# A change to a kernel

A Trainium2 kernel in raw Bass. Each change is traced through the code before it is run; then its result is given, and at the end why.

## The inputs

From the reference program:

~~~python
D_MODEL = 1024
BATCH = 1
SEQ = 512
DEPTH = 1
DEC_BATCH = 1
DEC_SEQ = 64
PAST_LEN = 512
CHUNK = 64
Q_BLOCK = 128
EPS = 1e-6
R_HEADS = 4
R_DK = 128
R_DV = 2 * R_DK
ROPE_BASE = 10000.0
D_HEADS = 4
D_DH = 128
D_DV = 2 * D_DH
R_QK_W = R_HEADS * R_DK
R_V_W = R_HEADS * R_DV
D_QK_W = D_HEADS * 2 * D_DH
D_V_W = D_HEADS * D_DV
SPLITS = (R_QK_W, R_QK_W, R_V_W, R_V_W, D_QK_W, D_QK_W, D_V_W, D_MODEL, D_MODEL)
SPLIT_POINTS = tuple(int(s) for s in np.cumsum(SPLITS)[:-1])
IN_W = int(sum(SPLITS))
N_GROUPS = 4
EXP_PER_GROUP = 4
N_EXPERTS = N_GROUPS * EXP_PER_GROUP
TOP_K = 2
D_FF = 512
kernel_name = "hybrid_retention_diffattn_hmoe_stream_step"
F32 = jnp.float32
_drawn_inputs = setup_inputs
def setup_inputs(seed: int = 0) -> dict:
    key = jax.random.key(seed)
    ks = jax.random.split(key, 32)
    nrm = lambda k, shape, scale: jax.random.normal(k, shape, F32) * scale
    gain = lambda k, shape: 1.0 + 0.02 * jax.random.normal(k, shape, F32)
    L = DEPTH
    return {
        "x_prompt": nrm(ks[0], (BATCH, SEQ, D_MODEL), 1.0),
        "x_sample": nrm(ks[1], (DEC_BATCH, DEC_SEQ, D_MODEL), 1.0),
        "cache_k": nrm(ks[2], (L, DEC_BATCH, PAST_LEN, D_HEADS, 2 * D_DH), 1.0),
        "cache_v": nrm(ks[3], (L, DEC_BATCH, PAST_LEN, D_HEADS, D_DV), 1.0),
        "state_ret": nrm(ks[4], (L, DEC_BATCH, R_HEADS, R_DK, R_DV), 1.0),
        "g_mix": gain(ks[5], (L, D_MODEL)),
        "w_in": nrm(ks[6], (L, D_MODEL, IN_W), D_MODEL ** -0.5),
        "g_q": gain(ks[7], (L, D_DH)),
        "g_k": gain(ks[8], (L, D_DH)),
        "lambda_q1": nrm(ks[9], (L, D_DH), 0.1),
        "lambda_k1": nrm(ks[10], (L, D_DH), 0.1),
        "lambda_q2": nrm(ks[11], (L, D_DH), 0.1),
        "lambda_k2": nrm(ks[12], (L, D_DH), 0.1),
        "g_ret": gain(ks[13], (L, R_DV)),
        "w_ret_o": nrm(ks[14], (L, R_V_W, D_MODEL), R_V_W ** -0.5),
        "g_sub": gain(ks[15], (L, D_DV)),
        "w_diff_o": nrm(ks[16], (L, D_V_W, D_MODEL), D_V_W ** -0.5),
        "w_out": nrm(ks[17], (L, D_MODEL, D_MODEL), D_MODEL ** -0.5),
        "g_ffn": gain(ks[18], (L, D_MODEL)),
        "w_group": nrm(ks[19], (L, D_MODEL, N_GROUPS), D_MODEL ** -0.5),
        "b_group": nrm(ks[20], (L, N_GROUPS), 0.01),
        "w_expert": nrm(ks[21], (L, D_MODEL, N_EXPERTS), D_MODEL ** -0.5),
        "b_expert": nrm(ks[22], (L, N_EXPERTS), 0.01),
        "w_gate": nrm(ks[23], (L, N_EXPERTS, D_MODEL, D_FF), D_MODEL ** -0.5),
        "w_up": nrm(ks[24], (L, N_EXPERTS, D_MODEL, D_FF), D_MODEL ** -0.5),
        "w_down": nrm(ks[25], (L, N_EXPERTS, D_FF, D_MODEL), D_FF ** -0.5),
    }
def setup_inputs(seed=0):
    import zlib
    import numpy as np
    out = dict(_drawn_inputs(seed))
    spreads = {}
    factors = {'g_k': 2.703,
     'g_ret': 2.899,
     'g_sub': 7.526,
     'b_group': 18.273,
     'b_expert': 16.227,
     'g_ffn': 3.097}
    for name, (base, spread) in spreads.items():
        noise = np.random.default_rng([zlib.crc32(name.encode()), seed]).standard_normal(out[name].shape)
        drawn = base * np.exp(spread * noise) if base else spread * noise
        out[name] = __import__('jax').numpy.asarray(drawn.astype(out[name].dtype))
    for name, factor in factors.items():
        out[name] = (out[name] * factor).astype(out[name].dtype)
    return out
~~~

## The kernel

This version passes the check below. Parts that the changes do not touch are left out, as marked.

~~~python
import math
import numpy as np
import concourse.bass as bass
from concourse import mybir
P = 128
D_MODEL = 1024
PROMPT = 512
SAMPLE = 64
PAST = 512
CHUNK = 64
TT = 5
PT = PROMPT // P
# ... lines 13 to 19 left out
KC = D_MODEL // P
COLS = 512
# ... lines 22 to 24 left out
XW = D_MODEL + 32
# ... lines 26 to 30 left out
BLK = 2048
WR = 4
RAW, SPL = 12, 8
IN_CHUNKS = IN_W // COLS
OUT_CHUNKS = 3 * D_MODEL // COLS
CHUNKS = IN_CHUNKS + OUT_CHUNKS
PURE = 8
BPC = D_MODEL * COLS // P // BLK
N0 = CHUNKS * BPC
# ... lines 40 to 45 left out
BLOCK = 32
STRIPS = P // BLOCK
TURNED = 16 * STRIPS * TT
# ... lines 49 to 53 left out
SECTION = [("k", 4096, 0), ("k", 4608, 512), ("q", 3072, 0), ("q", 3584, 512), ("rq", 0, 0), ("rk", 512, 0),
           ("v", 5120, 0), ("v", 5632, 512), ("rv", 1024, 0), ("rv", 1536, 512), ("gd", 7168, 0), ("gd", 7680, 512),
           ("rg", 2048, 0), ("rg", 2560, 512), ("gr", 6144, 0), ("gr", 6656, 512)]
DVE_CHUNKS = [c for c, (kind, _, _) in enumerate(SECTION) if kind in ("k", "q", "rq", "rk")]
GAMMA = [1.0 - 2.0 ** (-5.0 - h) for h in range(H)]
def shape_constants():
# ... lines 60 to 67 left out
    empty[:, :, D_MODEL] = SINK + np.arange(2 * P).reshape(2, P)
# ... lines 69 to 76 left out
    for h, g in enumerate(GAMMA):
# ... lines 78 to 88 left out
        self.eng, self.sem, self.n, self.base = eng, sem, 0, 0
# ... lines 90 to 93 left out
def build(nc, a, o):
# ... lines 95 to 112 left out
    fold = after("fold", [SAMPLE, COLS], f32)
# ... lines 114 to 135 left out
    X = end[0]
    stage_at = [X + 10240, X + 20480, X]
    stage = [at(f"stage{i}", [P, TT, COLS], f32, stage_at[i]) for i in range(3)]
    ring = stage[2]
    x_tok = at("x_tok", [P, TT, D_MODEL], f32, X + 30720)
    xT = at("xT", [P, KC, REAL], f32, X + 10240)
    warm = at("warm", [P, COLS], bf16, X + 51200)
    gmix_col = at("gmix_col", [P, KC], f32, X + 59392)
    sq_x = at("sq_x", [P, D_MODEL], f32, X + 98304)
    rot = at("rot", [P, 4, TT, DK // 2], f32, X + 77312)
    rot_tmp = after("rot_tmp", [P, 4, H, DK // 2], f32)
    sq_tmp = after("sq_tmp", [P, COLS], f32)
    od = at("od", [P, TT, D_MODEL], f32, X + 10240)
    turned = [at("turned0", [P, TT, COLS], f32, X + 30720), at("turned1", [P, TT, COLS], f32, X + 58880)]
# ... lines 150 to 179 left out
    ro = at("ro", [P, TT, D_MODEL], f32, X + 77312)
    gate_at = [X + 45056, X + 58880, X, X + 30720, X + 98304]
    gate = [at(f"gate{i}", [P, TT, COLS], f32, gate_at[i]) for i in range(5)]
    res0 = [at("res00", [P, COLS], f32, X + 53248), at("res01", [P, COLS], f32, X + 67072)]
    gffn = at("gffn", [P, D_MODEL], f32, X + 40960)
    md, x2 = od, ro
    od_turned = [at("od_turned0", [P, D_MODEL], f32, X + 98304), at("od_turned1", [P, D_MODEL], f32, X + 102400)]
    ro_turned = [at("ro_turned0", [P, D_MODEL], f32, X + 69120), at("ro_turned1", [P, D_MODEL], f32, X + 73216)]
# ... lines 188 to 211 left out
    raw_x = [at(f"raw_x{i}", [P, BLK], f32, at_) for i, at_ in enumerate(extra_at)]
    lo_x = [at(f"lo_x{i}", [P, BLK], f32r, at_) for i, at_ in enumerate(extra_at)]
# ... lines 214 to 226 left out
    y_exp0, y_exp1 = at("y_exp0", [P, D_MODEL], f32, X + 53248), at("y_exp1", [P, D_MODEL], f32, S_AT + 32768)
    y_exp = (y_exp0, y_exp1)
    rows_a = at("rows_a", [P, D_MODEL], f32, X + 93696)
# ... lines 230 to 237 left out
    ps = nc.alloc_psum_tensor("ps", [P, 8, COLS], f32)
# ... lines 239 to 241 left out
    zT = {"k": scratch("zT_k", D_MODEL, ROWS), "q": scratch("zT_q", D_MODEL, ROWS),
          "rq": scratch("zT_rq", COLS, ROWS), "rk": scratch("zT_rk", COLS, ROWS)}
    z = {"rk": scratch("z_rk", ROWS, COLS),
         "rv": scratch("z_rv", ROWS, D_MODEL), "rg": scratch("z_rg", ROWS, D_MODEL),
         "gr": scratch("z_gr", ROWS, D_MODEL), "gd": scratch("z_gd", ROWS, D_MODEL),
         "k": o["k_new"], "v": o["v_new"]}
    src_T = [None] + [scratch(f"src_T{s}", TT * D_MODEL, P) for s in (1, 2, 3)]
    x_slots = scratch("x_slots", PAD + 2 * P, XW)
    y_dram = o["y"]
    def tiles(ap, c0, c1, t0=0, t1=TT):
        return ap[t0 * P:t1 * P, c0:c1].rearrange("(t p) c -> p t c", p=P)
    def sem(name):
        return nc.alloc_semaphore(name)
    raw_full = [sem(f"raw_full{s}") for s in range(RAW)]
    hi_ready, lo_ready, blocks_used = sem("hi_ready"), sem("lo_ready"), sem("blocks_used")
    gmix_in, ident_in, gen_in, x_scaled = sem("gmix_in"), sem("ident_in"), sem("gen_in"), sem("x_scaled")
    raw_early, hi_early, lo_early = [sem(f"raw_early{i}") for i in range(3)], sem("hi_early"), sem("lo_early")
# ... lines 259 to 265 stand in the diff
    fold_ready, folded = sem("fold_ready"), sem("folded")
    z_ready, z_evacuated, z_staged = sem("z_ready"), sem("z_evacuated"), sem("z_staged")
    stage_stored = [sem(f"stage_stored{i}") for i in range(3)]
    ring_stored = [sem(f"ring_stored{t}") for t in range(TT)]
    z_turned, turned_stored = sem("z_turned"), [sem("turned_stored0"), sem("turned_stored1")]
    kq_in, lam_loaded = [sem("kq_in0"), sem("kq_in1")], sem("lam_loaded")
    v_in, vc_in = [sem("v_in0"), sem("v_in1")], sem("vc_in")
    vhi_ready, vlo_ready, mix_low = sem("vhi_ready"), sem("vlo_ready"), sem("mix_low")
    tr_ready, tr_evacuated = sem("tr_ready"), sem("tr_evacuated")
    lam_dots, lam_exps = sem("lam_dots"), sem("lam_exps")
    scores_ready, max_ready, exp_ready = sem("scores_ready"), sem("max_ready"), sem("exp_ready")
    mix_ready = sem("mix_ready")
    av_ready, o_squared, o_copied = sem("av_ready"), sem("o_squared"), sem("o_copied")
    rqk_in = [sem("rqk_in0"), sem("rqk_in1")]
    rv_in = [sem("rv_in0"), sem("rv_in1")]
    st_loaded = sem("st_loaded")
    s_ready, s_decayed, kw_ready, qint_ready = sem("s_ready"), sem("s_decayed"), sem("kw_ready"), sem("qint_ready")
# ... lines 283 to 289 stand in the diff
    wrs_ready, x2_squared, x2_rooted = sem("wrs_ready"), sem("x2_squared"), sem("x2_rooted")
    y_init, slots_empty = sem("y_init"), sem("slots_empty")
    logits_ready, top_ready, exps_ready = sem("logits_ready"), sem("top_ready"), sem("exps_ready")
    sel_ready, pos_ready, npass_ready = sem("sel_ready"), sem("pos_ready"), sem("npass_ready")
    row_ready, dispatched, meta_ready = sem("row_ready"), sem("dispatched"), sem("meta_ready")
    x_loaded = [sem("x_loaded0"), sem("x_loaded1")]
    slots_ready, onehot_ready = sem("slots_ready"), sem("onehot_ready")
    sample_kept, rows_a_in = sem("sample_kept"), sem("rows_a_in")
    x_tr, xhi_ready, xlo_ready = sem("x_tr"), sem("xhi_ready"), sem("xlo_ready")
    silu_ready, act_ready = sem("silu_ready"), sem("act_ready")
    a_tr, ahi_ready, alo_ready = sem("a_tr"), sem("ahi_ready"), sem("alo_ready")
    y_evac, y_scattered = sem("y_evac"), [sem("y_scattered0"), sem("y_scattered1")]
    y_half_ready, y_half_landed = sem("y_half_ready"), sem("y_half_landed")
    def chunk_block(n):
        c, half = divmod(n, BPC)
        if c < IN_CHUNKS:
            w, c0 = a["w_in"][0], SECTION[c][1]
        else:
            p, j = divmod(c - IN_CHUNKS, 2)
            w, c0 = a[("w_diff_o", "w_ret_o", "w_out")[p]][0], j * COLS
        return w[half * 512:(half + 1) * 512, c0:c0 + COLS].rearrange("(k p) c -> p k c", p=P)
# ... lines 311 to 334 left out
    def dense_hi(act, n):
        act.wait_ge(raw_full[dense_raw(n)], 16 * (n // WR + 1 if n < LAST else 1))
        if n >= LAST:
            act.wait_ge(p_evacuated, TT * (3 + n - LAST))
        elif n >= WR:
            act.wait_ge(blocks_used, n - WR + 1)
        nc.scalar.copy(hi_slots[dense_hi_at(n)], raw_slots[dense_raw(n)]).then_inc(hi_ready, 1)
    def dense_lo(dve, n):
        dve.wait_ge(hi_ready, n + 1)
        nc.vector.tensor_tensor(lo_slots[dense_raw(n)], raw_slots[dense_raw(n)], hi_slots[dense_hi_at(n)].bitcast(f32),
                                ALU.subtract).then_inc(lo_ready, 1)
# ... lines 346 to 371 left out
    def wait_product(eng, ready, chunks_before, c, t):
        if t < TT - 1:
            eng.wait_ge(ready, (TT - 1) * (c - chunks_before) + t + 1)
        else:
            eng.wait_ge(blocks_used, BPC * (c + 1))
    def out_unit(x, t):
        return TT * x + t if x < 4 else 4 * TT + 2 * ORDER.index(t) + x - 4
    def wait_out(eng, x, t):
# ... lines 380 to 383 left out
        else:
            eng.wait_ge(blocks_used, BPC * (IN_CHUNKS + x + 1))
# ... lines 386 to 392 left out
    small_n = {key: n for n, key in enumerate(mixes)}
# ... lines 394 to 396 left out
    def values_split(h, t):
        return (TT + PT) * h + sum(len(V_TILES[k]) for k in range(t + 1))
# ... lines 399 to 407 left out
    def scores_view(g):
# ... lines 409 to 411 left out
        return psf[:, 2 * COLS:2 * COLS + 2 * (PAST + SAMPLE)].rearrange("p (m c) -> p m c", m=2)
# ... lines 413 to 416 left out
    def first_landed(i):
        n, j = (0, i) if i < 3 else (1, i - 3)
        return raw_full[n] if i in (2, 4) else raw_early[i if i < 3 else i - 1]
    def first_count(i, early, whole):
        return (whole, 1 if i == 2 else 2) if i in (2, 4) else (early, (1, 2, None, 3)[i])
    def first_block(t, i):
        k0, k1 = FIRST_PARTS[i]
        return t[:, k0 // 4, k0 % 4 * COLS:((k1 - 1) % 4 + 1) * COLS]
    def source_column(s, t, half):
        return (ORDER[0] if s == 4 and t == ORDER[PT] and half == 0 else t) * P
    def source_bank(u):
        return 5 + u % 2
    BY_PE = source_unit(3, PT)
    def turned_source(s, t, c0, c1):
# ... lines 431 to 443 stand in the diff
    block = nc.Block()
    block.__enter__()
    @block.sync
    def _(sp):
# ... lines 448 to 453 stand in the diff
                sp.wait_ge(blocks_used, n - WR + 1)
# ... lines 455 to 461 stand in the diff
            if i == 0:
                sp.dma_start(gmix_col[:, :], a["g_mix_col"]).then_inc(gmix_in, 16)
            if i >= 2:
                sp.dma_start(first_block(raw, i).rearrange("p (k c) -> p k c", k=k1 - k0),
                             chunk_block(k0 // 4)[:, k0 % 4:(k1 - 1) % 4 + 1, :]).then_inc(first_landed(i), 16)
        dense_load(2)
# ... lines 468 to 474 stand in the diff
            i = DVE_CHUNKS.index(c)
            kind, _, c0 = SECTION[c]
            sp.wait_ge(z_turned, i + 1)
            for q in range(STRIPS):
                columns = zT[kind][c0:c0 + COLS, :].rearrange("(j a) (t q b) -> q a t j b", a=BLOCK, q=STRIPS, b=BLOCK)
# ... lines 480 to 512 stand in the diff
            g = n - FILL_AT
            if 0 <= g < NG:
                e = EPG * g
                sp.dma_start(x_slots[e * CAP:(e + EPG) * CAP, :].rearrange("(e c) x -> c e x", e=EPG)[0:P, :, :],
                             a["c_empty"][g % 2].unsqueeze(1).to_broadcast([P, EPG, XW])).then_inc(slots_empty, 16)
            elif g == NG:
                both = a["c_empty"].rearrange("s p x -> (s p) x")
                sp.dma_start(x_slots[PAD:PAD + 2 * P, :], both).then_inc(slots_empty, 16)
                sp.dma_start(y_dram[SINK:SINK + 2 * P, :], both[:, 0:D_MODEL]).then_inc(y_init, 16)
        def expert_load(j, i, q, e, kind, part):
            m = expert_block(i, q)
            if j is None and m < RAW:
# ... lines 525 to 533 stand in the diff
                elif m == SPL:
                    sp.wait_ge(y_init, 16 * TT)
                    sp.wait_ge(sample_kept, 16)
                    sp.wait_ge(row_ready, TT)
                    sp.wait_ge(x_loaded[1], 16)
                elif m == SPL + 2:
                    sp.wait_ge(x_loaded[0], 16)
            else:
                sp.wait_ge(blocks_used, number(0 if j is None else j, i, q) - RAW + 1)
            w, e = a[kind][0], EXPERT[e]
            if kind == "w_down":
                src = w[e, part * 256:(part + 1) * 256, :].rearrange("(p k) c -> p k c", p=P)
                dst = raw_of(i, q).rearrange("p (k c) -> p k c", k=2)
            else:
                src = w[e, part * 512:(part + 1) * 512, :].rearrange("(p k) c -> p k c", p=P)
                dst = raw_of(i, q).rearrange("p (k c) -> p k c", k=4)
            sp.dma_start(dst, src).then_inc(full_of(i, q), 16)
        def keep_x2(t):
            sp.wait_ge(p_evacuated, x2_done(t))
            sp.dma_start(y_dram[t * P:(t + 1) * P, :], x2[:, t, :]).then_inc(sample_kept if t == PT else y_init, 16)
        def expert_pass(j):
            for i in range(NE):
                for q, (kind, part) in enumerate((("w_up", 0), ("w_up", 1), ("w_gate", 0), ("w_gate", 1))):
                    expert_load(j, i, q if i else 2 + q, i, kind, part)
                if j is None and i == 0:
# ... lines 559 to 565 left out
        sp.wait_ge(npass_ready, 1)
        passes = sp.value_load(npass[0:1, 0:1], min_val=1, max_val=TT)
        with sp.If(passes > 1):
            with sp.Fori(1, passes) as j:
                expert_pass(j)
        sp.wait_ge(y_half_landed, 16)
        for k in range(2):
            sp.wait_ge(y_scattered[k], 16 * (NE // 2))
    @block.gpsimd
    def _(pool):
        own = Steps(pool, pool_step)
        dma = pool.dma_start
# ... lines 578 to 592 left out
        def load_values(h):
            lo, up = h * DV, (h + 1) * DV
            dma(v_tok[:, h % 2, 0:PT, :], tiles(z["v"], lo, up, 0, PT)).then_inc(v_in[h % 2], 16)
            dma(v_tok[0:SAMPLE, h % 2, PT, :], z["v"][PROMPT:REAL, lo:up]).then_inc(v_in[h % 2], 16)
        def load_cached_values(h):
            dma(vc_tok[:, :, :], a["cache_v"][0, 0, :, h, :].rearrange("(t p) c -> p t c", p=P)).then_inc(vc_in, 16)
        def load_ret_keys(h):
            dma(rqT[h % 2][:, :], zT["rq"][h * DK:(h + 1) * DK, :]).then_inc(rqk_in[h % 2], 16)
            dma(rkT[h % 2][:, :], zT["rk"][h * DK:(h + 1) * DK, :]).then_inc(rqk_in[h % 2], 16)
            dma(rk_tok[:, h % 2, :, :], tiles(z["rk"], h * DK, (h + 1) * DK)).then_inc(rqk_in[h % 2], 16)
        def load_ret_values(h):
            dma(rv_tok[:, h % 2, :, :], tiles(z["rv"], h * DV, (h + 1) * DV)).then_inc(rv_in[h % 2], 16)
        def load_state(h):
            dma(st_in[:, :], a["state_ret"][0, 0, h]).then_inc(st_loaded, 16)
        def store_states(h):
# ... lines 608 to 613 stand in the diff
        def load_residual(t):
            if t == 0:
                for k in range(2):
                    dma(res0[k][:, :], a["x_prompt"][0, 0:P, k * COLS:(k + 1) * COLS]).then_inc(res_in[0], 16)
            elif t < PT:
                dma(rows_out[:, t, 0:D_MODEL], a["x_prompt"][0, t * P:(t + 1) * P, :]).then_inc(res_in[t], 16)
            else:
                dma(rows_out[0:SAMPLE, t, 0:D_MODEL], a["x_sample"][0]).then_inc(res_in[t], 16)
        for c, (kind, _, c0) in enumerate(SECTION[0:PURE]):
            if c == PURE - 1:
                load_keys(1)
                pool.wait_ge(turned_stored[1], 3 * TURNED)
                pool.wait_ge(stage_stored[0], stored(PURE - 2, 0))
                load_values(0)
                load_cached_values(0)
# ... lines 629 to 634 left out
            elif kind in "kv":
                dma(tiles(z[kind], c0, c0 + COLS, 0, PT), stage[c % 3][:, 0:PT, :]).then_inc(stage_stored[c % 3], 16)
                dma(z[kind][PROMPT:REAL, c0:c0 + COLS], stage[c % 3][0:SAMPLE, PT, :])\
                    .then_inc(stage_stored[c % 3], 16)
            else:
                dma(tiles(z[kind], c0, c0 + COLS), stage[c % 3][:, :, :]).then_inc(stage_stored[c % 3], 16)
            if c == 4:
                for n, name in enumerate(("lambda_q1", "lambda_k1", "lambda_q2", "lambda_k2")):
# ... lines 643 to 647 left out
        for u in range(TT * PURE, TT * IN_CHUNKS):
# ... lines 649 to 682 left out
            else:
                r = g - UNITS
                h = r // TT
                if r == 1:
                    pool.wait_ge(av_ready, UNITS)
                    load_state(0)
                    load_ret_values(1)
                if t == PT and h + 2 < H:
                    pool.wait_ge(kw_ready, h + 1)
                    pool.wait_ge(qint_ready, h + 1)
                    pool.wait_ge(s_ready, TT * (h + 1))
                    load_ret_keys(h + 2)
                if t == 0 and h >= 1:
                    pool.wait_ge(state_evacuated, TT * h)
                    load_state(h)
# ... lines 698 to 703 stand in the diff
                    for k in range(TT):
                        pool.wait_ge(ring_stored[k], 16 * (14 - PURE))
                    load_gate("gd", 0, 0)
            kind, _, c0 = SECTION[c]
            pool.wait_ge(z_evacuated, u + 1)
            dma(z[kind][t * P:(t + 1) * P, c0:c0 + COLS], ring[:, t, :]).then_inc(ring_stored[t], 16)
        pool.wait_ge(state_evacuated, UNITS)
        for k in range(TT):
            pool.wait_ge(ring_stored[k], 16 * (14 - PURE))
        load_gate("rg", 1, 3)
        for k in range(TT):
            pool.wait_ge(ring_stored[k], 16 * (IN_CHUNKS - PURE))
        load_gate("rg", 0, 2)
# ... lines 717 to 723 stand in the diff
        pool.wait_ge(src_ready, TT)
        dma(count_up[:, :], a["c_count"]).then_inc(router_in, 16)
# ... lines 726 to 735 stand in the diff
            else:
                pool.wait_ge(src_transposed, 2)
            load_residual(t)
        pool.wait_ge(slots_empty, 16 * (NG + 1))
        for n, t in enumerate(ORDER):
            rows = P if t < PT else SAMPLE
            if n == TT - BY_PRODUCT:
                pool.wait_ge(dispatched, 16 * 2 * n)
                pool.wait_ge(sample_kept, 16)
                dma(rows_a[:, :], x_slots[CAP * EXPERT[0]:CAP * EXPERT[0] + P, 0:D_MODEL]).then_inc(rows_a_in, 16)
            pool.wait_ge(row_ready, n + 1)
            if n == TT - BY_PRODUCT:
                pool.wait_ge(rows_a_in, 16)
            for k in range(2):
# ... lines 750 to 767 left out
        def scatter_half(c, e, landed):
            pool.wait_ge(y_evac, 2 * e + c + 1)
            pool.wait_ge(y_scattered[(NE - 1) % 2], 16 * (e // 2))
            pool.indirect_dma_start(out=y_dram.rearrange("r (c x) -> (r c) x", c=2),
                                    out_offset=bass.IndirectOffsetOnAxis(ap=s_half[:, c:c + 1], axis=0),
                                    in_=y_exp[(NE - 1) % 2][:, c * COLS:(c + 1) * COLS], in_offset=None,
# ... lines 774 to 794 left out
        def last_scatters(j):
            for c, landed in enumerate((y_half_landed, y_scattered[(NE - 1) % 2])):
# ... lines 797 to 815 left out
    def _(act):
# ... lines 817 to 832 left out
            if i == 0:
                act.wait_ge(gmix_in, 16)
            act.wait_ge(xT_in[i], 16)
            for k in range(*FIRST_PARTS[i]):
                nc.scalar.activation(s_hi[:, k, 0:REAL], xT[:, k, :], ACT.Copy, scale=gmix_col[:, k:k + 1])\
                    .then_inc(xThi_ready, 1)
        def source_hi(s, t, halves=(0, 1)):
            rows = P if t < PT else SAMPLE
            for half in halves:
                u = source_unit(s, t) + half
                act.wait_ge(src_transposed, u - BY_PE + 1)
                if len(halves) == 1 and half == 0:
                    act.wait_ge(logits_ready, 1)
                c0 = source_column(s, t, half)
# ... lines 847 to 860 stand in the diff
                                 accum_out=stat[:, 0, t, 0:1]).then_inc(x_squared, 1)
        first_load(0)
        first_load(1)
        act.wait_ge(warm_ready, 1)
        own(nc.scalar.activation(sq_x[:, 0:1], eps[:, 0:1], ACT.Copy))
        tokens_hi(0)
        first_hi(0)
        for i in range(1, len(FIRST_PARTS)):
            first_hi(i)
            tokens_hi(i)
        dense_hi(act, 2)
        dense_hi(act, 3)
        act.wait_ge(x_padded, 1)
        for t in range(TT):
# ... lines 875 to 905 left out
        def evacuate(key, pairs):
            act.wait_ge(tr_ready, small_n[key] + 1)
            for n, (dst, src) in enumerate(pairs):
# ... lines 909 to 935 left out
        def square_x2(t):
            rows = slice(0, P if t < PT else SAMPLE)
            act.wait_ge(p_evacuated, x2_done(t))
            nc.scalar.activation(psf[rows, 3 * COLS:5 * COLS], x2[rows, t, :], ACT.Square,
                                 accum_out=stat[rows, 0, t, 0:1]).then_inc(x2_squared, 1)
        def root_x2(t):
            rows = slice(0, P if t < PT else SAMPLE)
            act.wait_ge(x2_squared, ORDER.index(t) + 1)
            nc.scalar.activation(x2_rms[rows, 0, t:t + 1], stat[rows, 0, t, 0:1], ACT.Sqrt, scale=1.0 / D_MODEL,
# ... lines 945 to 955 left out
        for c in range(PURE):
            kind = SECTION[c][0]
            for t in range(TT):
# ... lines 959 to 962 left out
                if c and t in (1, 2):
                    dense_hi(act, 2 * c + 1 + t)
# ... lines 965 to 977 left out
        for g in range(UNITS):
# ... lines 979 to 989 left out
            if t in (1, 2):
                dense_hi(act, 2 * c + 1 + t)
            evacuate_z(c, t)
            if g >= 2:
                square_o(g - 2)
        for r in range(UNITS):
            h, t = divmod(r, TT)
            c = PURE + H + h
            if r == 0:
                mixed_part(UNITS - 1)
            if t in (1, 2):
                dense_hi(act, 2 * c + 1 + t)
            if r == 2:
                root()
            if r == UNITS - 1:
                open_gate(0)
# ... lines 1006 to 1011 stand in the diff
                square_ro(r - 1)
        square_ro(UNITS - 1)
        loaded_hi(1, PT)
        root()
        def lower_half_of(x):
            wait_out(act, x, PT)
            if x == 0:
                act.wait_ge(z_evacuated, TT * IN_CHUNKS)
            else:
                act.wait_ge(p_evacuated, TT * x if x < 5 else out_unit(4, PT) + 1)
            lower_half(out_unit(x, PT) % 2)
# ... lines 1023 to 1030 stand in the diff
                    dense_hi(act, LAST)
                if x % 2 == 1 and t >= 2:
# ... lines 1033 to 1038 stand in the diff
        source_hi(3, PT)
        for n, t in enumerate(ORDER):
            if n:
                square_x2(ORDER[n - 1])
                source_hi(4, ORDER[n - 1])
                root_x2(ORDER[n - 1])
            if t == PT:
                lower_half_of(4)
                lower_half_of(5)
            if n in (2, 3):
                split_hi(act, 0, 0, n)
            if n == PT:
                source_hi(4, t, (0,))
            if n:
                exps(ORDER[n - 1])
# ... lines 1054 to 1072 left out
        def weigh(j, i, step, q_end):
# ... lines 1074 to 1081 left out
            for c in range(2):
                if i == NE - 1 and c == 1:
                    act.wait_ge(blocks_used, number(j, step, q_end))
                nc.scalar.activation(y_exp[i % 2][:, c * COLS:(c + 1) * COLS], ps[:, (0 if i == NE - 1 else 2) + c, :], ACT.Copy,
# ... lines 1086 to 1130 left out
    def _(dve):
# ... lines 1132 to 1139 left out
            own(v.reciprocal(stat[:, 3, :, :], stat[:, 2, :, :]))
        def source_lo(s, t, halves=(0, 1)):
            for half in halves:
                u = source_unit(s, t) + half
                dve.wait_ge(shi_ready, u + 1)
                ks, rows = slice(4 * half, 4 * half + 4), P if t < PT else SAMPLE
                c0 = source_column(s, t, half)
                hi = s_hi[:, ks, c0:c0 + rows]
                lo = s_lo[:, ks, c0:c0 + rows] if t < PT else s_hi[:, ks, c0 + rows:c0 + 2 * rows]
                v.tensor_tensor(lo, ps[:, source_bank(u), :].rearrange("p (k c) -> p k c", k=4)[:, :, 0:rows],
                                hi.bitcast(f32), ALU.subtract).then_inc(slo_ready, 1)
        def loaded_lo(s, t):
            rows, c0 = P if t < PT else SAMPLE, t * P
            dve.wait_ge(shi_ready, source_unit(s, t) + 2)
            hi = s_hi[:, :, c0:c0 + rows]
# ... lines 1155 to 1164 stand in the diff
            dve.wait_ge(fold_ready, n + 1)
            return v.tensor_tensor(fold[:, :], ps[0:SAMPLE, bank, :], fold[:, :], ALU.add)
        def sum_dense(c):
            sum_halves(z_bank(TT * c + PT), c).then_inc(folded, 1)
        own(v.memset(stat[:, :, :, :], 1.0))
        own(v.memset(eps[:, :], EPS))
        v.memset(warm[:, :], 0.0).then_inc(warm_ready, 1)
        v.memset(x_tok[SAMPLE:P, PT, :], 0.0).then_inc(x_padded, 1)
        def tokens_lo(i):
            for k in range(*FIRST_PARTS[i]):
                dve.wait_ge(xThi_ready, k + 1)
                v.scalar_tensor_tensor(s_lo[:, k, :], xT[:, k, 0:PROMPT], gmix_col[:, k:k + 1],
                                       s_hi[:, k, 0:PROMPT].bitcast(f32), ALU.mult, ALU.subtract)
                v.scalar_tensor_tensor(s_hi[:, k, REAL:ROWS], xT[:, k, PROMPT:REAL], gmix_col[:, k:k + 1],
                                       s_hi[:, k, PROMPT:REAL].bitcast(f32), ALU.mult, ALU.subtract)\
# ... lines 1180 to 1189 left out
        dense_lo(dve, 2)
        dense_lo(dve, 3)
        dve.wait_ge(x_squared, TT)
        ask_root(stat[:, 0, :, :], D_MODEL)
# ... lines 1194 to 1222 left out
        for c, (kind, _, _) in enumerate(SECTION[0:PURE]):
# ... lines 1224 to 1228 left out
            for t in range(TT):
# ... lines 1230 to 1254 left out
                if c and t in (1, 2):
                    dense_lo(dve, 2 * c + 1 + t)
# ... lines 1257 to 1280 left out
        def values_lo(h, t):
            for n, (k, cached) in enumerate(V_TILES[t]):
# ... lines 1283 to 1291 left out
        for g in range(UNITS):
# ... lines 1293 to 1303 left out
            if t in (1, 2):
                dense_lo(dve, 2 * c + 1 + t)
# ... lines 1306 to 1314 left out
        def norm_attention(t):
            for h, ins in enumerate(head_norm(od, t, gsub)):
# ... lines 1317 to 1319 left out
                else:
                    ins.then_inc(src_ready, 1)
# ... lines 1322 to 1339 left out
        for r in range(UNITS):
# ... lines 1341 to 1355 left out
            if t in (1, 2):
                dense_lo(dve, 2 * c + 1 + t)
# ... lines 1358 to 1364 left out
            if r in (4, 6, 8, 10, 12):
                norm_attention((r - 4) // 2)
                dve.wait_ge(src_ready, (r - 4) // 2 + 1)
                turn_source(1, (r - 4) // 2)
# ... lines 1369 to 1381 left out
        def gated_ro(t):
            for ins in head_norm(ro, t, gret):
                own(ins)
            for k in range(2):
                dve.wait_ge(gate_in[2 + k], 16)
                part = ro[:, t, k * COLS:(k + 1) * COLS]
                ins = v.tensor_tensor(part, part, gate[2 + k][:, t, :], ALU.mult)
                ins.then_inc(*((dve_step, 1) if k == 0 else (src_ready, 1)))
            own.n += 1
# ... lines 1391 to 1396 left out
        def router_weights():
            dve.wait_ge(router_in, 80)
            dve.wait_ge(src_ready, TT)
            own(v.tensor_tensor(w_r[:, :, :], w_r[:, :, :], gffn_col[:, :].unsqueeze(2).to_broadcast([P, KC, NR]),
                                ALU.mult))
            own(v.tensor_copy(w_rs[:, :, 0:NR], w_r[:, :, :]))
            v.tensor_tensor(w_rs[:, :, NR:2 * NR], w_r[:, :, :], w_rs[:, :, 0:NR].bitcast(f32), ALU.subtract)\
                .then_inc(wrs_ready, 1)
        def evacuate_out(x, t):
            p, k = divmod(x, 2)
            if t == PT:
                wait_out(dve, x, t)
                own(sum_halves(out_unit(x, t) % 2, IN_CHUNKS + x))
            else:
                wait_out(dve, x, t)
            rows, cols = slice(0, P if t < PT else SAMPLE), slice(k * COLS, (k + 1) * COLS)
            out = md[rows, t, cols]
# ... lines 1414 to 1420 stand in the diff
                v.tensor_tensor(out, product_t, g_t, ALU.mult).then_inc(p_evacuated, 1)
            elif p == 1:
                own(v.tensor_tensor(g_t, product_t, g_t, ALU.mult))
                v.tensor_tensor(out, out, g_t, ALU.add).then_inc(p_evacuated, 1)
            else:
                v.tensor_tensor(x2[rows, t, cols], product_t, g_t, ALU.add).then_inc(p_evacuated, 1)
        for x in range(4):
            c = IN_CHUNKS + x
            for t in range(TT):
# ... lines 1430 to 1443 stand in the diff
                if x == 2 and t == 3:
                    router_weights()
                if x == 3 and t == 3:
                    dense_lo(dve, LAST)
                if x % 2 == 1 and t >= 2:
                    loaded_lo(2 + x // 2, t - 2)
                if x == 2 and t < 2:
                    loaded_lo(2, 3 + t)
        def rows_of_tile(t):
            rows = slice(0, P if t < PT else SAMPLE)
            v.scalar_tensor_tensor(rows_out[rows, t, 0:D_MODEL], x2[rows, t, :], x2_rms[rows, 1, t:t + 1],
                                   gffn[rows, :], ALU.mult, ALU.mult)
        def root_of_tile(t):
            rows = slice(0, P if t < PT else SAMPLE)
# ... lines 1458 to 1499 left out
        def place_rows(t):
            rows = slice(0, P if t < PT else SAMPLE)
            w_out = rows_out[rows, t, D_MODEL + 1:D_MODEL + 1 + NE]
# ... lines 1503 to 1513 left out
        dense_lo(dve, LAST + 1)
# ... lines 1515 to 1517 left out
        v.memset(rows_out[:, :, D_MODEL + 1 + NE:XW], 0.0)
        v.tensor_copy(rows_out[:, :, D_MODEL:D_MODEL + 1], tok_id.unsqueeze(2))
        for n, t in enumerate(ORDER):
# ... lines 1521 to 1559 left out
        def row_notes(i):
            row = x_exp[i % 2][:, D_MODEL:D_MODEL + 1]
# ... lines 1562 to 1566 left out
            v.tensor_copy(slot_w[:, i:i + 1], x_exp[i % 2][:, D_MODEL + 1 + EXPERT[i]:D_MODEL + 2 + EXPERT[i]]).then_inc(meta_ready, 1)
# ... lines 1568 to 1594 left out
        before = [own.n]
# ... lines 1596 to 1623 left out
        before[0] = own.n
# ... lines 1625 to 1629 left out
    def _(pe):
# ... lines 1631 to 1642 left out
        def dense(s, c, t, ready, within=None):
# ... lines 1644 to 1656 left out
            for k in range(KC):
                half, kk = divmod(k, 4)
                n, cols = BPC * c + half, slice(kk * COLS, (kk + 1) * COLS)
# ... lines 1660 to 1669 left out
                if k == 3 and within is not None:
# ... lines 1671 to 1684 left out
        def scores(g):
# ... lines 1686 to 1691 left out
            base = 2 * COLS
            for m in range(2):
# ... lines 1694 to 1697 left out
                else:
                    first, width = base + m * (PAST + SAMPLE), PAST + SAMPLE
                    cut = COLS - first % COLS
# ... lines 1701 to 1731 left out
        def first_chunk():
            def rows(t):
                return slice(t * P, (t + 1) * P)
            for i, (k0, k1) in enumerate(FIRST_PARTS):
                pe.wait_ge(*first_count(i, hi_early, hi_ready))
                for k in range(k0, k1):
                    half, cols = k // 4, slice(k % 4 * COLS, (k % 4 + 1) * COLS)
# ... lines 1739 to 1853 left out
        for n, t in enumerate(ORDER):
# ... lines 1855 to 1883 left out
        for half in range(2):
            placed_rows(1, half)
        positions(PT)
        for half in range(2):
# ... lines 1888 to 1893 left out
        def rows_in(j, i):
# ... lines 1895 to 1902 left out
        def up_gate(j, i, e, q0, first=False):
# ... lines 1904 to 1908 left out
            for b in range(4):
# ... lines 1910 to 1912 left out
                if first and e == 0 and b == 3:
                    rows_in(j, 1)
# ... lines 1915 to 1917 left out
                for kk in range(4):
                    k, cols = 4 * (b % 2) + kk, slice(kk * COLS, (kk + 1) * COLS)
# ... lines 1920 to 1928 left out
        def down(j, i, e, q0, first=False, between=False):
# ... lines 1930 to 1932 left out
            for b in range(2):
                q = q0 + b
                pe.wait_ge(lo_ready, number(j, i, q) + 1)
                for kk in range(2):
                    for c in range(2):
                        k, cols = 2 * b + kk, slice((2 * kk + c) * COLS, (2 * kk + c + 1) * COLS)
# ... lines 1939 to 1943 left out
        def down_by_halves(j, e):
# ... lines 1945 to 1947 left out
            for c in range(2):
                for k in range(FK):
                    q, cols = k // 2, slice((2 * (k % 2) + c) * COLS, (2 * (k % 2) + c + 1) * COLS)
# ... lines 1951 to 1953 left out
        def expert_pass(j):
# ... lines 1955 to 1958 left out
            else:
                rows_in(j, 0)
                up_gate(j, 0, e0, 2)
                rows_in(j, 1)
                acts_in(e0)
            up_gate(j, 1, e0 + 1, 0, first)
            rows_in(j, 2)
            down(j, 1, e0, 4, first)
            for i in range(2, NE - 1):
                acts_in(e0 + i - 1)
                up_gate(j, i, e0 + i, 0)
                rows_in(j, i + 1)
# ... lines 1971 to 1982 left out
def stored(c, s):
    return sum({"k": 32, "v": 32, "rk": 16}.get(SECTION[k][0], 0) for k in range(min(c + 1, PURE)) if k % 3 == s)
_INS = ["x_prompt", "x_sample", "cache_v", "state_ret", "w_in", "g_q", "g_k", "lambda_q1",
        "lambda_k1", "lambda_q2", "lambda_k2", "g_ret", "w_ret_o", "g_sub", "w_diff_o", "w_out", "g_ffn", "w_group",
        "b_group", "w_expert", "b_expert", "w_gate", "w_up", "w_down"]
_OUTS = {"y": (SINK + 2 * P, D_MODEL), "k_new": (REAL, D_MODEL), "v_new": (REAL, D_MODEL),
         "s_prompt": (H, DK, DV), "s_sample": (H, DK, DV)}
def kernel(**inputs):
# ... lines 1991 to 1994 left out
    x_T = np.concatenate([inputs["x_prompt"][0], inputs["x_sample"][0]], axis=0).T
# ... lines 1996 to 2008 left out
~~~

## The check

Each version is built for the chip and then run in the instruction-level simulator with its race detector on. The run must end, and the outputs must be finite and agree with the reference within bounds. A version can fail by a data race, a semaphore race, a deadlock, NaN or inf, wrong values, a read of memory that it has not written, or a refusal by the build. The simulator fills memory that was never written with NaN and refuses most reads of bytes that still belong to an earlier tile.

## Change 1, to the kernel above

~~~diff
--- before.py
+++ after.py
@@ -259,7 +259,7 @@
     xT_in = [sem(f"xT_in{i}") for i in range(len(FIRST_PARTS))]
     warm_ready, xThi_ready, xTlo_ready = sem("warm_ready"), sem("xThi_ready"), sem("xTlo_ready")
     rot_in, ret_in, router_in = sem("rot_in"), sem("ret_in"), sem("router_in")
-    rows_in = [sem(f"rows_in{t}") for t in range(TT)]
+    x_in = [sem(f"x_in{t}") for t in range(TT)]
     x_padded, x_squared, ms_ready, rms_ready = sem("x_padded"), sem("x_squared"), sem("ms_ready"), sem("rms_ready")
     shi_ready, slo_ready = sem("shi_ready"), sem("slo_ready")
     act_step, dve_step, pool_step = sem("act_step"), sem("dve_step"), sem("pool_step")
@@ -283,7 +283,7 @@
     ro_ready, ro_squared, ro_copied = sem("ro_ready"), sem("ro_squared"), sem("ro_copied")
     state_ready, state_evacuated, state_stored = sem("state_ready"), sem("state_evacuated"), sem("state_stored")
     src_ready, src_transposed, src_turned = sem("src_ready"), sem("src_transposed"), sem("src_turned")
-    src_stored = [sem("src_stored0"), sem("src_stored1")]
+    src_stored = [sem(f"src_stored{t}") for t in range(TT)]
     gate_in = [sem(f"gate_in{i}") for i in range(5)]
     gate_opened, res_in = sem("gate_opened"), [sem(f"res_in{t}") for t in range(TT)]
     p_ready, p_evacuated = sem("p_ready"), sem("p_evacuated")
@@ -431,13 +431,14 @@
         if s == 3:
             return ro[:, t, c0:c1]
         return (od_turned if s == 1 else ro_turned)[t % 2][:, c0:c1]
+    def turned_count(s, t, half=0):
+        return TT * (s - 1) + PT * half + t + 1
     def stored_source(s, t, half=0):
-        tiles_of = [k for k in range(PT if s == 3 else TT) if k % 2 == t % 2 and k <= t]
-        strips = sum(STRIPS if k < PT else SAMPLE // BLOCK for k in tiles_of)
-        whole = 2 * STRIPS + (SAMPLE // BLOCK if t % 2 == PT % 2 else 0)
-        return 16 * (whole * min(s - 1, 2) + 2 * STRIPS * half + strips)
+        return 16 * (STRIPS if t < PT else SAMPLE // BLOCK) * (s + half)
+    def source_columns(half):
+        return (0, D_MODEL) if half is None else (half * COLS, (half + 1) * COLS)
     def landed_source(s, t, half=0):
-        return 16 * (s + 1 + half)
+        return 16 * (s + half)
     def source_rows(s, t):
         rows = P if t < PT else SAMPLE
         return (od if s != 2 else ro)[:, t, :].rearrange("p (k c) -> p k c", k=KC)[:, :, 0:rows]
@@ -448,6 +449,8 @@
         def dense_load(n):
             if n == LAST:
                 sp.wait_ge(state_stored, 32 * H)
+                for t in (3, PT):
+                    sp.wait_ge(src_stored[t], stored_source(2, t))
             elif n > LAST:
                 sp.wait_ge(src_ready, 2 * TT)
             elif n >= WR:
@@ -455,7 +458,7 @@
             sp.dma_start(raw_slots[dense_raw(n)].rearrange("p (k c) -> p k c", k=4), chunk_block(n))\
                 .then_inc(raw_full[dense_raw(n)], 16)
         def load_x(t):
-            sp.dma_start(x_tok[:, t, :], a["x_prompt"][0, t * P:(t + 1) * P, :]).then_inc(rows_in[t], 16)
+            sp.dma_start(x_tok[:, t, :], a["x_prompt"][0, t * P:(t + 1) * P, :]).then_inc(x_in[t], 16)
         for i, (k0, k1) in enumerate(FIRST_PARTS):
             sp.dma_start(xT[:, k0:k1, :], a["x_T"][k0 * P:k1 * P, :].rearrange("(k p) c -> p k c", p=P))\
                 .then_inc(xT_in[i], 16)
@@ -468,7 +471,7 @@
         dense_load(3)
         for t in range(PT):
             load_x(t)
-        sp.dma_start(x_tok[0:SAMPLE, PT, :], a["x_sample"][0]).then_inc(rows_in[PT], 16)
+        sp.dma_start(x_tok[0:SAMPLE, PT, :], a["x_sample"][0]).then_inc(x_in[PT], 16)
         sp.dma_start(ident, a["c_gen"][:, 0:P]).then_inc(ident_in, 16)
         sp.dma_start(gen[:, P:], a["c_gen"][:, P:]).then_inc(gen_in, 16)
         def store_turned(c):
@@ -480,33 +483,7 @@
                 blocks = turned[i % 2][q * BLOCK:(q + 1) * BLOCK, :, :].rearrange("a t (j b) -> a t j b", b=BLOCK)
                 for t in range(TT):
                     sp.dma_start(columns[q][:, t], blocks[:, t]).then_inc(turned_stored[i % 2], 16)
-        def reload_sources(s, ts, n_turned, half=None):
-            c0, c1 = (0, D_MODEL) if half is None else (half * COLS, (half + 1) * COLS)
-            for i, t in enumerate(ts):
-                sp.wait_ge(src_turned, n_turned + i + 1)
-                blocks = turned_source(s, t, c0, c1)
-                columns = src_T[s][t * D_MODEL + c0:t * D_MODEL + c1, :]\
-                    .rearrange("(j a) (q b) -> q a j b", a=BLOCK, q=STRIPS, b=BLOCK)
-                for q in range(STRIPS if t < PT else SAMPLE // BLOCK):
-                    sp.dma_start(columns[q], blocks[q * BLOCK:(q + 1) * BLOCK, :].rearrange("a (j b) -> a j b", b=BLOCK))\
-                        .then_inc(src_stored[t % 2], 16)
-            for t in ts[-2:]:
-                sp.wait_ge(src_stored[t % 2], stored_source(s, t, half or 0))
-            for t in ts:
-                sp.dma_start(source_rows(s, t)[:, c0 // P:c1 // P, :],
-                             src_T[s][t * D_MODEL + c0:t * D_MODEL + c1, 0:P if t < PT else SAMPLE]
-                             .rearrange("(k p) c -> p k c", p=P)).then_inc(rows_in[t], 16)
         for n in range(4, N0):
-            if n == BPC * 15:
-                reload_sources(1, (0, 1), 0)
-            if n == BPC * 16:
-                reload_sources(1, (2, 3, 4), 2)
-            if n == BPC * 18:
-                reload_sources(2, (0, 1, 2), TT)
-            if n == BPC * 19:
-                reload_sources(2, (3, 4), TT + 3)
-            if n == BPC * 20:
-                reload_sources(3, (0, 1, 2, 3), 2 * TT, 0)
             dense_load(n)
             if n % BPC == 1 and n // BPC - 3 in DVE_CHUNKS:
                 store_turned(n // BPC - 3)
@@ -525,9 +502,6 @@
                 if m < 2:
                     sp.wait_ge(p_evacuated, TT * (m + 1))
                 elif m < WR:
-                    if m == 2:
-                        reload_sources(3, (0, 1), 2 * TT + PT, 1)
-                        reload_sources(3, (2, 3), 2 * TT + PT + 2, 1)
                     sp.wait_ge(blocks_used, LAST - 2)
                 elif m < SPL:
                     sp.wait_ge(blocks_used, LAST - 1 + m - WR)
@@ -608,6 +582,12 @@
             pool.wait_ge(state_evacuated, TT * (h + 1))
             dma(o["s_prompt"][h], st_out[:, 0, :]).then_inc(state_stored, 16)
             dma(o["s_sample"][h], st_out[:, 1, :]).then_inc(state_stored, 16)
+        def reload_source(s, t, half=None):
+            c0, c1 = source_columns(half)
+            pool.wait_ge(src_stored[t], stored_source(s, t, half or 0))
+            dma(source_rows(s, t)[:, c0 // P:c1 // P, :],
+                src_T[s][t * D_MODEL + c0:t * D_MODEL + c1, 0:P if t < PT else SAMPLE]
+                .rearrange("(k p) c -> p k c", p=P)).then_inc(res_in[t], 16)
         def load_gate(kind, half, i):
             c0 = half * COLS
             dma(gate[i][:, :, :], tiles(z[kind], c0, c0 + COLS)).then_inc(gate_in[i], 16)
@@ -698,6 +678,8 @@
                     if h + 1 < H:
                         load_ret_values(h + 1)
                     store_states(h - 1)
+                if r in range(6, 6 + 2 * TT, 2):
+                    reload_source(1, (r - 6) // 2)
                 if r == 17:
                     pool.wait_ge(kw_ready, H)
                     pool.wait_ge(s_ready, TT * (H - 1))
@@ -717,7 +699,7 @@
         load_gate("gd", 1, 1)
         pool.wait_ge(ro_squared, UNITS)
         for t in (3, PT):
-            pool.wait_ge(src_stored[t % 2], stored_source(1, t))
+            pool.wait_ge(src_stored[t], stored_source(1, t))
         load_gate("gr", 0, 4)
         store_states(H - 1)
         dma(gffn[:, :], a["g_ffn"][0].partition_broadcast(P)).then_inc(router_in, 16)
@@ -726,10 +708,15 @@
         dma(w_r[:, :, 0:NG], a["w_group"][0].rearrange("(k p) c -> p k c", p=P)).then_inc(router_in, 16)
         dma(gffn_col[:, :], a["g_ffn_col"]).then_inc(router_in, 16)
         dma(w_r[:, :, NG:NG + NE], a["w_expert"][0].rearrange("(k p) c -> p k c", p=P)).then_inc(router_in, 16)
+        for t in range(TT):
+            reload_source(2, t)
         pool.wait_ge(src_ready, 2 * TT)
         load_gate("gr", 1, 2)
         pool.wait_ge(p_evacuated, 2 * TT)
         load_residual(0)
+        for half in range(2):
+            for t in range(PT):
+                reload_source(3, t, half)
         for t in range(1, TT):
             if t < PT:
                 pool.wait_ge(slo_ready, source_unit(3, t) + 2)
@@ -847,14 +834,25 @@
                 nc.scalar.copy(s_hi[:, 4 * half:4 * half + 4, c0:c0 + rows],
                                ps[:, source_bank(u), :].rearrange("p (k c) -> p k c", k=4)[:, :, 0:rows])\
                     .then_inc(shi_ready, 1)
+        def store_source(s, t, half=None):
+            c0, c1 = source_columns(half)
+            act.wait_ge(src_turned, turned_count(s, t, half or 0))
+            if half:
+                act.wait_ge(res_in[t], landed_source(s, t))
+            columns = src_T[s][t * D_MODEL + c0:t * D_MODEL + c1, :]\
+                .rearrange("(j a) (q b) -> q a j b", a=BLOCK, q=STRIPS, b=BLOCK)
+            blocks = turned_source(s, t, c0, c1)
+            for q in range(STRIPS if t < PT else SAMPLE // BLOCK):
+                act.dma_start(columns[q], blocks[q * BLOCK:(q + 1) * BLOCK, :].rearrange("a (j b) -> a j b", b=BLOCK))\
+                    .then_inc(src_stored[t], 16)
         def loaded_hi(s, t):
             rows = P if t < PT else SAMPLE
             if s > 1:
                 wait_out(act, 2 * s - 3, t)
-            act.wait_ge(rows_in[t], landed_source(s, t, 1 if s == 3 else 0))
+            act.wait_ge(res_in[t], landed_source(s, t, 1 if s == 3 else 0))
             nc.scalar.copy(s_hi[:, :, t * P:t * P + rows], source_rows(s, t)).then_inc(shi_ready, 2)
         def square_x(t):
-            act.wait_ge(rows_in[t], 16)
+            act.wait_ge(x_in[t], 16)
             if t:
                 act.wait_ge(x_squared, t)
             nc.scalar.activation(sq_x[:, :], x_tok[:, t, :], ACT.Square,
@@ -1006,6 +1004,8 @@
             evacuate_z(c, t)
             if r < 2:
                 square_o(UNITS - 2 + r)
+            if r in range(5, 5 + 2 * TT, 2):
+                store_source(1, (r - 5) // 2)
             if r >= 16:
                 loaded_hi(1, r - 16)
             if r >= 1:
@@ -1023,8 +1023,8 @@
         for x in range(4):
             c = IN_CHUNKS + x
             for t in range(TT):
-                if t in (1, 2):
-                    dense_hi(act, 2 * c + 1 + t)
+                if t in ((0, 1) if x == 0 else (1, 2)):
+                    dense_hi(act, 2 * c + 1 + t + (x == 0))
                 if x == 0 and t == 3:
                     open_gate(1)
                 if x == 3 and t == 3:
@@ -1033,6 +1033,13 @@
                     loaded_hi(2 + x // 2, t - 2)
                 if x == 2 and t < 2:
                     loaded_hi(2, 3 + t)
+                if x == 0 and 1 <= t < PT:
+                    store_source(2, t - 1)
+                if x == 1 and t == 0:
+                    store_source(2, 3)
+                    store_source(2, PT)
+                if x >= 2 and t < PT:
+                    store_source(3, t, x - 2)
             lower_half_of(x)
         dense_hi(act, LAST + 1)
         loaded_hi(3, 3)
@@ -1155,10 +1162,10 @@
             lo = s_lo[:, :, c0:c0 + rows] if t < PT else s_hi[:, :, c0 + rows:c0 + 2 * rows]
             v.tensor_tensor(lo, source_rows(s, t), hi.bitcast(f32), ALU.subtract).then_inc(slo_ready, 2)
         def turn_source(s, t, half=None):
-            c0, c1 = (0, D_MODEL) if half is None else (half * COLS, (half + 1) * COLS)
+            c0, c1 = source_columns(half)
             rows = slice(0, P if t < PT else SAMPLE)
             if s < 3 and t >= 2:
-                dve.wait_ge(src_stored[t % 2], stored_source(s, t - 2))
+                dve.wait_ge(src_stored[t - 2], stored_source(s, t - 2))
             v.transpose(turned_source(s, t, c0, c1)[rows], (od if s != 2 else ro)[rows, t, c0:c1])\
                 .then_inc(src_turned, 1)
         def sum_halves(bank, n):
@@ -1414,7 +1421,7 @@
             if p < 2:
                 g_t = open_gates(p, k)[rows, t, :]
             else:
-                dve.wait_ge(res_in[t], 32 if t == 0 else 16)
+                dve.wait_ge(res_in[t], (landed_source(3, t, 1) if t < PT else landed_source(2, t)) + (32 if t == 0 else 16))
                 g_t = rows_out[rows, t, cols] if t else res0[k][:, :]
             product_t = ps[rows, out_unit(x, t) % 2, :] if t < PT else fold[:, :]
             if p == 0:
@@ -1430,14 +1437,15 @@
                 if x == 0 and t == 0:
                     take_root()
                 evacuate_out(x, t)
-                if t in (1, 2):
-                    dense_lo(dve, 2 * c + 1 + t)
-                if x == 0:
-                    gated_ro(t)
-                    if t == 1:
+                if t in ((0, 1) if x == 0 else (1, 2)):
+                    dense_lo(dve, 2 * c + 1 + t + (x == 0))
+                if x == 0 and t >= 1 or x == 1 and t == 0:
+                    k = t - 1 if x == 0 else PT
+                    gated_ro(k)
+                    if k == 1:
                         dve.wait_ge(state_stored, 32 * H)
-                    dve.wait_ge(src_ready, TT + t + 1)
-                    turn_source(2, t)
+                    dve.wait_ge(src_ready, TT + k + 1)
+                    turn_source(2, k)
                 if x >= 2 and t < PT:
                     dve.wait_ge(p_evacuated, TT * x + t + 1)
                     turn_source(3, t, x - 2)
~~~

### Trace

1. The hunks in order.
- `rows_in` becomes `x_in`, used for the x_tok loads.
- `src_stored` grows from two semaphores by parity to five, one per tile.
- `turned_count`, `stored_source`, `source_columns` and `landed_source` hold the new counts: `16 * strips * (s + half)` and `16 * (s + half)`.
- SP: `dense_load(LAST)` waits on `src_stored[3]` and `src_stored[PT]`. `reload_sources` and its seven calls go.
- Pool: new `reload_source`, which increments `res_in[t]`. Source 1 is called at r = 6, 8, 10, 12, 14, source 2 after the router loads, and source 3 after `load_residual(0)`.
- ACT: new `store_source`, DMAs on the ACT queue counted on `src_stored[t]`. `loaded_hi` waits on `res_in[t]`, and `square_x` on `x_in[t]`.
- ACT and DVE: for x = 0, the dense splits move from t = 1, 2 to t = 0, 1.
- DVE: `turn_source` waits on the semaphore of tile t - 2, `evacuate_out` adds the landed count to the residual count, and `gated_ro` runs one tile later.

2. Names. `x_in` has five entries. SP increments entries 0 to 3 in `load_x` and entry PT in the x_sample load, 16 each, and `square_x` waits for 16. The printed `rows_in(j, i)` on the tensor engine is its own function. The rename closes.

3. `src_stored` counts. Tiles below PT have 4 strips, so source 1 ends at 64, source 2 at 128, and source 3 at 192 after half 0 and 256 after half 1. Tile 4 has 2 strips: 32, then 64. These match `stored_source`.
`turned_count` gives 1..5, 6..10, 11..14 and 15..18. The transposes run in that order on DVE: source 1 at r = 4..12, source 2 from x = 0, t = 1 to x = 1, t = 0, then source 3. The counts agree.

4. Can source 1 deadlock? DVE turns tile 0 at r = 4, ACT stores it at r = 5, and pool waits for 64 at r = 6. DVE turns tile 2 at r = 8 after `src_stored[0]` reaches 64, a store ACT issued at r = 5. The last trip is r = 12, 13, 14, before `loaded_hi(1, 0)` at r = 16. No edge points back.

5. Can source 2 deadlock? DVE at x = 0, t = 1 handles k = 0, and ACT stores tile 0 at x = 0, t = 1. The middle trip t = 3 has DVE k = 2 and ACT tile 2. At x = 1, t = 0, DVE turns tile 4 after `src_stored[2]` reaches 128, issued by ACT at x = 0, t = 3. ACT then stores tiles 3 and 4. Pool reloads 0..4 and only then waits for `src_ready >= 2 * TT`, which DVE reaches without those reloads. `loaded_hi(2, 0)` comes at x = 1, t = 2. This closes on `dve.wait_ge(src_stored[t - 2], stored_source(s, t - 2))`.

6. The moved dense splits. For x = 0, c = 16, the old t = 1 gave n = 34 and t = 2 gave 35. The new t = 0 gives 32 + 1 + 0 + 1 = 34 and t = 1 gives 35. `blocks_used` must reach 31 and 32, both passed when chunk 15 finishes. Same blocks, same order, no cycle.

7. `res_in[t]` for t = 1..3. The increments are source 1 (16), source 2 (32), source 3 half 0 (48), half 1 (64), then `load_residual(t)` (80). Pool issues `load_residual(t)` after `slo_ready` reaches `source_unit(3, t) + 2`, hence after `loaded_hi(3, t)` has passed its wait for 64. `evacuate_out` waits for 64 + 16 = 80. Tile 4 gets 16, 32, then the residual for 48, and the wait is `landed_source(2, 4) + 16` = 48. Those tiles are sound.

8. `res_in[0]`: is its order the same? Pool's lines read:
`pool.wait_ge(p_evacuated, 2 * TT)`
`load_residual(0)`
`for half in range(2):` ... `reload_source(3, t, half)`.
`load_residual(0)` makes two DMAs, each `.then_inc(res_in[0], 16)`. From 32, the order of issue is residual half 0, residual half 1, source 3 half 0, source 3 half 1, and the total is 96. The final wait, `landed_source(3, 0, 1) + 32` = 96, holds.

9. The intermediate waits on `res_in[0]` assume the order of the other tiles. `store_source(3, 0, 1)`, on ACT at x = 3, t = 0, does `act.wait_ge(res_in[t], landed_source(s, t))`, a wait for 48. It is meant to see source 3 half 0 back in `od[:, 0, 0:512]`. Starting from 32, one residual DMA is enough. Either of the two, or the reload, can supply the 16. The Trainium skill's page on DMA ("Bandwidth & Descriptors") says that DMAs are not completed in issue order and that increments of DMAs in flight on a shared semaphore can fill each other's count. So different increments can meet this wait.

10. Does another line order it? `src_turned` at 15 says only that DVE transposed half 1. Up to x = 3, t = 0, nothing on ACT waits for the reload of half 0 except this wait. Half 1's stores then increment `src_stored[0]` with no order against pool's wait for 192, so that wait too can be filled by the wrong stores.

11. Next, `loaded_hi(3, 0)` at x = 3, t = 2 does `act.wait_ge(res_in[t], landed_source(s, t, 1 if s == 3 else 0))`, a wait for 64. Base 32 plus the two residual DMAs is already 64. The copy `nc.scalar.copy(s_hi[...], source_rows(s, t))` then reads `od[:, 0, :]`, while `reload_source(3, 0, 1)` must first await stores that ACT issued only at x = 3, t = 0, and then write the same bytes. `wait_out(act, 3, 0)` concerns the product, not the reload. That is a data race on od, and a late reload would also give wrong rows. It comes later in the program than the wait for 48.

12. `evacuate_out` for x >= 4 overwrites ro, which is the source of the stores of source 3. For tile 0 the wait for 96 takes every increment, so this write is ordered. `dense_load(LAST)` gains waits for 128 and 64, both issued by ACT at x = 1, t = 0, so no deadlock comes from it. The region behind that slot is in left-out lines.

13. Weighing. No deadlock is seen, and operands and engines are legal: the ACT DMAs go between SBUF and DRAM with no cast. The fault lies in tile 0's shared `res_in[0]`, where the residual's 32 is issued ahead of source 3's increments. Met first is the wait for 48, which a residual load or the reload can satisfy. After it comes the wait for 64, with the unordered read of od. The forecast is a failure reported as a semaphore race, with a data race on od as the close alternative.

Verdict before the run: it fails with a semaphore race (chance of passing: 5 in 100).

### Result

The version failed with a semaphore race.

~~~text
SemaphoreRace: Activation (I-3059) waits for semaphore $214 res_in0 >= 48, which can be met by Pool (I-1302) (incremented it to 48) and also by Pool (I-1305) (incremented it to 80): on hardware the wait may pass after either.
~~~

## Trying a fix

Step 9 found this. Activation I-3059 is the half 1 `store_source(3, 0, 1)` wait for 48 on `res_in0`. By step 8's order, Pool I-1302 (to 48) is the first residual DMA and Pool I-1305 (to 80) the half 0 reload.

~~~diff
--- before.py
+++ after.py
@@ -714,9 +714,8 @@
         load_gate("gr", 1, 2)
         pool.wait_ge(p_evacuated, 2 * TT)
-        load_residual(0)
         for half in range(2):
             for t in range(PT):
                 reload_source(3, t, half)
-        for t in range(1, TT):
+        for t in range(TT):
             if t < PT:
                 pool.wait_ge(slo_ready, source_unit(3, t) + 2)
~~~

Tile 0's residual now follows `slo_ready` for `source_unit(3, 0) + 2`, hence Activation's wait for 64. Its reloads alone supply 48 and 64, and the last wait stays 96. Vector reaches that split at x = 3, t = 2, before any wait for the residual, so no cycle appears. What remains is a second fault hidden by this one, likely in memory shared through left-out lines. Chance of passing: 83 in 100.

The patched version passed the check.

The pass confirms that the new order closes the reported race and that no fault in left-out lines, at which the forecast guessed, fails the check; it was not run on a chip. The patch cures the fault. Pool now issues tile 0's residual after all the source 3 reloads, no longer ahead of them. Its added `slo_ready` wait is more than needed: tile 3's half 1 stores already follow `loaded_hi(3, 0)`, so a call between the two loops would do.

## Why change 1 failed

The deciding rule is that, for a `wait_ge` that counts DMA increments, an uncounted increment is harmless only when ordered after the wait, or after the increments that the wait counts. The DMA page of the Trainium skill agrees: DMAs in flight on one semaphore can fill each other's count. Before the change the reloads counted on `rows_in[t]` and the residuals on `res_in[t]`, so neither could fill the other's wait.

A chip could be harmed too: the residuals alone reach 64, so `loaded_hi(3, 0)` may read `od` before the reload lands (not run).

The trace in hindsight. The forecast was right, and steps 8 and 9 decided it. The wait for 64 and the read of `od` in step 11, and the `src_stored[0]` doubt in step 10, follow from the same order. The message reports neither, and the patched version has neither, since its tile 0 residuals come after the waits for 48 and 64. Its pass also settles the deadlock questions of steps 4 to 6 for the simulator. Step 12 left the region behind the `LAST` slot to left-out lines, and the pass shows no fault there.

To carry over. When a second kind of DMA joins a semaphore with cumulative thresholds, list its increments in issue order for each index, the special first tile included. Check that every intermediate wait can be met only by the transfer it names, not just that the final total agrees.
